# A change to a kernel

A Trainium2 kernel in raw Bass for eight cores. Each change is traced through the code before it is run; then its result is given, and at the end why.

## The inputs

From the reference program:

~~~python
D_MODEL = 1024
BATCH = 32
SEQ = 2048
DEPTH = 2
GRID_W = 64
CTX_LEN = 256
D_MIX = D_MODEL
EPS = 1e-6
HEAD_DIM = 64
ATT_HEADS = 8
ATT_KV_HEADS = 2
ATT_GROUP = ATT_HEADS // ATT_KV_HEADS
ATT_WIDTH = ATT_HEADS * HEAD_DIM
WINDOW = 128
ATT_BLOCK = 128
ROPE_BASE = 10000.0
GLA_HEADS = 4
GLA_DV = 64
GLA_DK = 32
GLA_WIDTH = GLA_HEADS * GLA_DV
GLA_GATE_RANK = 16
GLA_GATE_NORM = 16.0
GLA_CHUNK = 64
CONV_WIDTH = D_MIX - ATT_WIDTH - GLA_WIDTH
CONV_K = 3
N_EXPERTS = 16
N_GROUPS = 4
EXPERTS_PER_GROUP = N_EXPERTS // N_GROUPS
TOP_K = 2
D_EXPERT = D_MODEL // 2
IN_SIZES = (ATT_WIDTH, ATT_KV_HEADS * HEAD_DIM, ATT_KV_HEADS * HEAD_DIM,
            GLA_HEADS * GLA_DK, GLA_HEADS * GLA_DK, GLA_WIDTH, GLA_WIDTH, GLA_GATE_RANK, GLA_GATE_RANK,
            CONV_WIDTH, CONV_WIDTH, CONV_WIDTH)
N_IN = sum(IN_SIZES)
kernel_name = 'hybrid_dit_swa_gla_shortconv_grouped_moe'
def setup_inputs(seed: int = 0) -> dict:
    key = jax.random.key(seed)
    ks = jax.random.split(key, 22)
    def nrm(k, shape, scale):
        return jax.random.normal(k, shape, jnp.float32) * scale
    return {
        'x': nrm(ks[0], (BATCH, SEQ, D_MODEL), 1.0),
        'c': nrm(ks[1], (BATCH, D_MODEL), 1.0),
        'ctx': nrm(ks[2], (BATCH, CTX_LEN, D_MODEL), 1.0),
        'c_ctx': nrm(ks[3], (D_MODEL,), 1.0),
        'w_ada': nrm(ks[4], (DEPTH, D_MODEL, 6 * D_MODEL), 0.3 * D_MODEL ** -0.5),
        'b_ada': nrm(ks[5], (DEPTH, 6 * D_MODEL), 0.05),
        'norm_mix_g': 1.0 + nrm(ks[6], (DEPTH, D_MODEL), 0.05),
        'norm_ffn_g': 1.0 + nrm(ks[7], (DEPTH, D_MODEL), 0.05),
        'w_in': nrm(ks[8], (DEPTH, D_MODEL, N_IN), D_MODEL ** -0.5),
        'q_norm_g': 1.0 + nrm(ks[9], (DEPTH, HEAD_DIM), 0.05),
        'k_norm_g': 1.0 + nrm(ks[10], (DEPTH, HEAD_DIM), 0.05),
        'attn_sink': nrm(ks[11], (DEPTH, ATT_HEADS), 0.5),
        'gla_gate_w': nrm(ks[12], (DEPTH, 2, GLA_GATE_RANK, GLA_HEADS * GLA_DK), GLA_GATE_RANK ** -0.5),
        'gla_gate_b': nrm(ks[13], (DEPTH, 2, GLA_HEADS * GLA_DK), 0.1),
        'gla_norm_g': 1.0 + nrm(ks[14], (DEPTH, GLA_DV), 0.05),
        'conv_w': nrm(ks[15], (DEPTH, CONV_K, CONV_WIDTH), CONV_K ** -0.5),
        'w_out': nrm(ks[16], (DEPTH, D_MIX, D_MODEL), D_MIX ** -0.5),
        'w_router': nrm(ks[17], (D_MODEL, N_EXPERTS), D_MODEL ** -0.5),
        'b_router': nrm(ks[18], (N_EXPERTS,), 0.01),
        'w_gate_e': nrm(ks[19], (DEPTH, N_EXPERTS, D_MODEL, D_EXPERT), D_MODEL ** -0.5),
        'w_up_e': nrm(ks[20], (DEPTH, N_EXPERTS, D_MODEL, D_EXPERT), D_MODEL ** -0.5),
        'w_down_e': nrm(ks[21], (DEPTH, N_EXPERTS, D_EXPERT, D_MODEL), D_EXPERT ** -0.5),
    }
~~~

## The kernel

This version passes the check below. Parts that the changes do not touch are left out, as marked.

~~~python
import contextlib
import numpy as np
import concourse.bass as bass
import concourse.mybir as mybir
from concourse.bass_utils import run_bass_kernel_spmd
F32 = mybir.dt.float32
BF16 = mybir.dt.bfloat16
I32 = mybir.dt.int32
AF = mybir.ActivationFunctionType
ALU = mybir.AluOpType
AX = mybir.AxisListType
NCORES = 8
NB = 4
D = 1024
S = 2048
L = 256
T = L + S
NT = T // 128
BLKS = [(0, 256), (256, 768), (768, 1280), (1280, 1792), (1792, 2304)]
# ... lines 20 to 25 left out
HROWS = 16 * RM + TS
# ... lines 27 to 40 left out
    for (st, n) in free[:-1]:
# ... lines 42 to 53 left out
class V:
# ... lines 55 to 60 left out
    def re(self, pat, **kw):
        return V(self.ap.rearrange(pat, **kw), self.keys, self.excl)
    def bc(self, axis, shape):
        return V(self.ap.unsqueeze(axis).to_broadcast(list(shape)), self.keys, self.excl)
# ... lines 65 to 67 left out
    def __init__(self, ap, name, G, excl=False):
        self.ap = ap
        self.name = name
        self.G = G
# ... lines 72 to 75 left out
    def all(self):
        return V(self.ap, _auto_keys(self.name, self.ap, self.G), self.excl)
def DR(ap, keys=()):
    return V(ap, keys)
# ... lines 80 to 107 left out
class Prog:
    ENGS = ("pe", "act", "dve", "pool", "sp")
    def __init__(self, nc):
# ... lines 111 to 113 left out
        self.last_w = {}
# ... lines 115 to 119 left out
        self.nseq = 0
# ... lines 121 to 123 left out
    def sbuf(self, name, shape, dtype, G=1024):
        t = self.es.enter_context(self.nc.sbuf_tensor(name, list(shape), dtype))
        return T_(t[:], name, G)
    def psum(self, name, shape, dtype=F32, G=2048):
        t = self.es.enter_context(self.nc.psum_tensor(name, list(shape), dtype))
        return T_(t[:], name, G, excl=True)
# ... lines 130 to 134 left out
    def op(self, eng, fn, reads=(), writes=(), dma_tag=None, after=None, nbytes=0):
        self.seq.append(dict(eng=eng, fn=fn, reads=tuple(reads), writes=tuple(writes), dma_tag=dma_tag,
                             after=after, nbytes=nbytes))
        self.nseq += 1
        return self.nseq - 1
    def commit(self, o):
        eng, fn, reads, writes, dma_tag = o["eng"], o["fn"], o["reads"], o["writes"], o["dma_tag"]
        idx = len(self.ops)
# ... lines 143 to 149 stand in the diff
        for k in wk:
# ... lines 151 to 156 stand in the diff
            if Dd["dma_tag"] is not None:
                waits.append(("dma", Dd["dma_tag"], self.tag_cum[Dd["dma_tag"]]))
            else:
                if Dd["eng"] == eng and eng == "pe":
                    continue
                Dd["flag"] = True
                waits.append(("eng", Dd["eng"], d))
        if o["after"] is not None:
            d = self.place[o["after"]]
# ... lines 166 to 170 left out
        self.ops.append(dict(eng=eng, fn=fn, waits=waits, dma_tag=dma_tag, flag=False, count=None))
        wks = set(wk)
        for k in wks:
            self.last_w[k] = idx
            self.readers[k] = {}
        for k in rk:
# ... lines 177 to 181 left out
        eng = o["eng"]
# ... lines 183 to 197 left out
    def flush(self, inorder=False):
# ... lines 199 to 208 left out
        last_w = {}
        readers = {}
        for i, o in enumerate(ops):
            rk = [k for v in o["reads"] if not v.excl for k in v.keys]
            wk = [k for v in o["writes"] for k in v.keys] + [k for v in o["reads"] if v.excl for k in v.keys]
            deps = set()
# ... lines 215 to 257 left out
        while left:
# ... lines 259 to 269 left out
            while pend[e] and pend[e][0][0] <= t:
                _, i = hpop(pend[e])
                hpush(ready[e], (-prio[i], i))
            _, i = hpop(ready[e])
            left -= 1
            free[e] = t + cost[i]
            end = free[e]
            if ops[i]["dma_tag"] is not None:
                dma_free = max(dma_free, end + 1500.0) + ops[i]["nbytes"] / 180.0
                end = dma_free + 500.0
# ... lines 280 to 287 left out
        self.ops.append(dict(eng=eng, fn=None, waits=[("dma", tag, self.tag_cum[tag])], dma_tag=None,
                             flag=False, count=None))
    def dma(self, eng, out, in_, tag, after=None):
        return self.op(eng, lambda e: e.dma_start(out=out.ap, in_=in_.ap), reads=[in_], writes=[out], dma_tag=tag,
                       after=after, nbytes=_nbytes(in_.ap))
    def scatter(self, dst, idx, src, tag):
        return self.op("pool", lambda e: e.indirect_dma_start(
            out=dst.ap, out_offset=bass.IndirectOffsetOnAxis(ap=idx.ap, axis=0), in_=src.ap, in_offset=None),
            reads=[src, idx], writes=[dst], dma_tag=tag, nbytes=_nbytes(src.ap))
# ... lines 297 to 300 left out
    def mm(self, out, lhsT, rhs, start=True, stop=True):
        return self.op("pe", lambda e: e.matmul(out.ap, lhsT.ap, rhs.ap, start=start, stop=stop),
                       reads=[lhsT, rhs], writes=[out])
    def transpose(self, out, in_, ident):
        return self.op("pe", lambda e: e.transpose(out.ap, in_.ap, ident.ap), reads=[in_, ident], writes=[out])
    def act(self, out, in_, func, bias=None, scale=None):
        reads = [in_]
        kw = {}
        if bias is not None:
            if isinstance(bias, V):
                reads.append(bias)
                kw["bias"] = bias.ap
            else:
                kw["bias"] = bias
        if scale is not None:
            if isinstance(scale, V):
                reads.append(scale)
                kw["scale"] = scale.ap
            else:
                kw["scale"] = scale
        return self.op("act", lambda e: e.activation(out.ap, in_.ap, func, **kw), reads=reads, writes=[out])
    def tt(self, out, a, b, op, eng="dve"):
        return self.op(eng, lambda e: e.tensor_tensor(out.ap, a.ap, b.ap, op), reads=[a, b], writes=[out])
    def ts(self, out, a, s1, op0, s2=None, op1=None, eng="dve"):
        reads = [a]
        x1 = s1
        if isinstance(s1, V):
            reads.append(s1)
            x1 = s1.ap
        x2 = s2
        if isinstance(s2, V):
            reads.append(s2)
            x2 = s2.ap
        if op1 is None:
            return self.op(eng, lambda e: e.tensor_scalar(out.ap, a.ap, x1, None, op0), reads=reads, writes=[out])
        return self.op(eng, lambda e: e.tensor_scalar(out.ap, a.ap, x1, x2, op0, op1), reads=reads, writes=[out])
    def stt(self, out, a, s, b, op0, op1, eng="dve"):
        reads = [a, b]
        x = s
        if isinstance(s, V):
            reads.append(s)
            x = s.ap
        return self.op(eng, lambda e: e.scalar_tensor_tensor(out.ap, a.ap, x, b.ap, op0, op1),
                       reads=reads, writes=[out])
    def copy(self, out, in_, eng="dve"):
# ... lines 346 to 348 left out
    def memset(self, out, val, eng="dve"):
        return self.op(eng, lambda e: e.memset(out.ap, val), reads=[], writes=[out])
    def reduce(self, out, in_, op, eng="dve"):
# ... lines 352 to 398 left out
class Ring:
    def __init__(self, items):
        self.items = items
        self.i = 0
    def next(self):
        x = self.items[self.i % len(self.items)]
        self.i += 1
        return x
class Arena:
    def __init__(self, P, name, nbytes, G=1024):
        self.t = P.es.enter_context(P.nc.sbuf_tensor(name, [128, nbytes // 2], BF16))
        self.name = name
        self.G = G
        self.nbytes = nbytes
    def view(self, off, shape, dtype, parts=128):
        n = 1
        for s in shape:
            n *= s
        nb = n * _dsize(dtype)
        assert off % 4 == 0 and off + nb <= self.nbytes, (off, nb, self.nbytes)
        ap = self.t[0:parts, off // 2:(off + nb) // 2]
        if dtype != BF16:
            ap = ap.bitcast(dtype)
        if len(shape) == 2:
            ap = ap.rearrange("p (a b) -> p a b", a=shape[0])
        elif len(shape) == 3:
            ap = ap.rearrange("p (a b c) -> p a b c", a=shape[0], b=shape[1])
        elif len(shape) == 4:
            ap = ap.rearrange("p (a b c d) -> p a b c d", a=shape[0], b=shape[1], c=shape[2])
        return T_(ap, self.name, self.G)
class Sub:
# ... lines 430 to 433 left out
    def view(self, off, shape, dtype, parts=128):
        n = 1
        for s in shape:
            n *= s
        assert off + n * _dsize(dtype) <= self.nbytes, (off, shape)
        return self.arena.view(self.base + off, shape, dtype, parts)
class Alloc:
    def __init__(self, arena, base, limit):
        self.arena = arena
        self.at = base
        self.limit = limit
    def __call__(self, shape, dtype, align=32):
        n = _dsize(dtype)
        for s in shape:
            n *= s
        n = (n + align - 1) // align * align
        v = self.arena.view(self.at, shape, dtype)
        self.at += n
        assert self.at <= self.limit, (self.at, self.limit)
        return v
BIGB = 196096
def build_program(nb=NB, nlayers=2):
    nc = bass.Bass("TRN2", target_bir_lowering=False)
    P = Prog(nc)
    def din(name, shape, dt=F32):
        return nc.dram_tensor(name, list(shape), dt, kind="ExternalInput").ap()
    def dint(name, shape, dt):
        return nc.dram_tensor(name, list(shape), dt, kind="Internal").ap()
    xT_d = din("xT", [nb, 128, 8, T])
# ... lines 463 to 469 left out
    cos_d = din("cosT", [128, T])
    sin_d = din("sinT", [128, T])
# ... lines 472 to 488 left out
    tab_d = dint("tab", [HROWS, 1], I32)
# ... lines 490 to 495 left out
    cosb_d = dint("cosb", [128, T], BF16)
    sinb_d = dint("sinb", [128, T], BF16)
    BIG = Arena(P, "BIG", BIGB, G=256)
    HT = BIG.view(0, [8, T], BF16)
    YT0 = 36864
    YTA = BIG.view(YT0, [4, T], BF16)
    YTG = BIG.view(YT0 + 18432, [NT, 2, 128], BF16)
    OF = BIG.view(YT0 + 18432, [NT, 256], BF16)
    YTC = BIG.view(YT0 + 27648, [2, T], BF16)
    R0 = 73728
    IDENT = P.sbuf("IDENT", [128, 128], F32)
    CB16 = P.sbuf("CB16", [128, 8, 128], BF16, G=256)
    (C_ONES, C_LINC, C_USTR, C_UINC, C_LSTR, C_PERM, C_BD64, C_IDB) = range(8)
    SEL = P.sbuf("SEL", [128, 128], BF16)
    SELM = P.sbuf("SELM", [128, 4], F32)
    HMASK = P.sbuf("HMASK", [128, 8], F32)
    HM4 = P.sbuf("HM4", [128, 4], BF16)
    BDM = P.sbuf("BDM", [128, 256], BF16)
    MOD = P.sbuf("MOD", [128, 2, 48, 5], F32, G=64)
    GS = P.sbuf("GS", [128, 2, 2, 8, 5], F32, G=64)
    GN = P.sbuf("GN", [128, 2, 2, 8], F32, G=64)
    BADA = P.sbuf("BADA", [128, 2, 48], F32, G=64)
    CT = P.sbuf("CT", [128, 8, 5], F32)
    SC = P.sbuf("SC", [128, 8, 5], F32)
    QKG = P.sbuf("QKG", [128, 2, 2], F32)
    CW = P.sbuf("CW", [128, 2, 2, 3], F32)
    GNG = P.sbuf("GNG", [128, 2, 64], F32)
    WR32 = P.sbuf("WR32", [128, 8, 16], F32)
    BRT = P.sbuf("BRT", [128, 16], F32, G=64)
    SKE = P.sbuf("SKE", [128, 16], F32, G=64)
# ... lines 526 to 535 stand in the diff
    TOK = P.sbuf("TOK", [128, NT0], I32)
    K512, I17, I51, R51 = RC[:, 0:18], RC[:, 18:35], RC[:, 35:86], RC[:, 86:137]
    PCOL, W4, BINIT, TRI = RC[:, 137:138], RC[:, 138:142], RC[:, 142:159], RC[:, 160:449]
    PS = [P.psum("PS%d" % i, [128, 512], F32) for i in range(8)]
    PSH = [T_(PS[i].ap.bitcast(BF16), "PS%d" % i, 2048, excl=True) for i in range(8)]
# ... lines 541 to 546 left out
    P.dma("sp", HMASK.all(), DR(cst_d[:, 8, 0:8]), "c0")
    P.dma("pool", HM4.all(), DR(cst_d[:, 8, 2:6]), "c1")
# ... lines 549 to 559 left out
    P.dma("pool", TOK.all(), DR(tok_d[:, 0:NT0]), "c1")
    P.dma("pool", GWB.all(), DR(gw_d), "c1")
    P.flush()
    def precast(l, after=None):
        P.dma("pool", DR(wtmb_d[l], [("wtmb", l)]), DR(wtm_d[l]), "pt%d" % l, after=after)
        for n in (6, 7, 8, 11, 13, 9, 12, 14, 10, 0, 1, 4, 2, 3, 5):
            P.dma("pool", DR(wfmb_d[l, n], [("wfmb", l, n)]), DR(wfm_d[l, n].rearrange("p a b -> p (a b)")),
# ... lines 567 to 575 stand in the diff
                   [("tab0",)] + [("tab", c, k) for c in range(NT0) for k in range(2)]), ZT.all(), "c2")
    P.act(SKE.all(), SKE.all(), AF.Exp)
    P.act(SC.all(), CT.all(), AF.Exp, scale=-1.0)
    P.ts(SC.all(), SC.all(), 1.0, ALU.add)
# ... lines 580 to 592 stand in the diff
            if n in (15, 39):
                s = 0 if n == 15 else 1
                for c in range(8):
                    P.ts(GS[:, l, s, c, :], MOD[:, l, (3 * s + 1) * 8 + c, :], 1.0, ALU.add,
                         GN[:, l, s, c:c + 1], ALU.mult)
    def modv(l, kind, c, row):
        return MOD[:, l, kind * 8 + c, row:row + 1]
    casts = []
    cast_tags = Ring(["pc0", "pc1"])
    def queue_casts(l):
        for e in range(NEXP):
            r = slice(e * 128, (e + 1) * 128)
# ... lines 605 to 607 left out
    def emit_cast(after=None):
        if casts:
            o, i, key = casts.pop(0)
            P.dma("pool", DR(o, [key]), DR(i.rearrange("p a b -> p (a b)")), cast_tags.next(), after=after)
    A = Alloc(BIG, R0, BIGB)
    XB = [A([8, 512], F32) for _ in range(2)]
    WOUT = A([8, 1024], BF16)
    HF = Ring([A([512], F32) for _ in range(2)])
    TMW = Ring([A([512], F32) for _ in range(2)])
    H2 = A([8, 512], BF16)
    HK = Ring([(A([1024], BF16), "hk%d" % k) for k in range(2)])
    SQW = Ring([A([2, 512], BF16) for _ in range(2)])
    RSW = A([512], F32)
# ... lines 621 to 634 stand in the diff
        P.gather(ya.all(), DR(ys_d, ykeys), POSY[:, 0, c:c + 1], ta)
        P.gather(yb.all(), DR(ys_d, ykeys), POSY[:, 1, c:c + 1], tb)
        P.act(ya.all(), ya.all(), AF.Identity, scale=GATE[:, 0, c:c + 1], bias=0.0)
        P.stt(ya.all(), yb.all(), GATE[:, 1, c:c + 1], ya.all(), ALU.mult, ALU.add)
        return ya
# ... lines 640 to 643 left out
    def norm1(l, j, ykeys):
# ... lines 645 to 647 left out
        for hb in range(9):
            t0 = hb * 256
            row = 4 if hb == 0 else j
            x = XN[hb % 2]
            if l > 0:
                yas = [gather_y(j * NT + 2 * hb + q, YA, YB, ykeys) for q in range(2)]
                for c in range(8):
                    ps = tp.next()
                    for q in range(2):
                        P.transpose(ps[:, q * 128:(q + 1) * 128], yas[q][:, c * 128:(c + 1) * 128], IDENT.all())
                    P.stt(x[:, c, :], ps[:, 0:256], modv(l - 1, 5, c, row), x[:, c, :], ALU.mult, ALU.add)
                P.dma("sp", DR(xs_d[j, :, :, t0:t0 + 256], [("xs", j, hb)]), x.all(), "xns%d" % (hb % 2))
            for h in range(2):
                P.act(SQN[:, 4 * h:4 * h + 4, :], x[:, 4 * h:4 * h + 4, :], AF.Square)
            for c in range(8):
# ... lines 663 to 672 stand in the diff
        t0, t1 = BLKS[bi]
        src = xT_d if l == 0 else xs_d
        for c in range(0, 8, 2):
            P.dma("sp", XB[bi % 2][:, c:c + 2, 0:t1 - t0],
                  DR(src[j, :, c:c + 2, t0:t1], [("xs", j, h) for h in range(t0 // 256, t1 // 256)] if l else []),
                  "xb%d%d" % (bi % 2, c))
    def w_stage(l, j, blks, tiles):
        projps = Ring([PS[0], PS[1]])
        P.dma("sp", WOUT.all().re("p a b -> p (a b)"), DR(woutb_d[l], [("woutb", l)]), "wo")
        def part_a(bi):
            t0, t1 = BLKS[bi]
            n = t1 - t0
            row = 4 if bi == 0 else j
            x = XB[bi % 2]
            for d in range(8):
                ps = projps.next()
                for k in range(8):
                    if k < 4:
                        y = YTA[:, k, t0:t1]
                    elif k < 6:
                        y = YTG[:, t0 // 128:t1 // 128, k - 4, :]
                    else:
                        y = YTC[:, k - 6, t0:t1]
                    o = ps[:, 0:n]
# ... lines 697 to 702 left out
        def part_b(bi):
            t0, t1 = BLKS[bi]
            n = t1 - t0
            row = 4 if bi == 0 else j
# ... lines 707 to 714 left out
            for c in range(8):
                tm = TMW.next()
                hf = HF.next()
                P.stt(tm[:, 0:n], x[:, c, 0:n], GS[:, l, 1, c, row:row + 1], RSW[:, 0:n], ALU.mult, ALU.mult)
                P.act(H2[:, c, 0:n], tm[:, 0:n], AF.Identity, bias=modv(l, 3, c, row), scale=1.0)
                P.ts(hf[:, 0:n], tm[:, 0:n], modv(l, 3, c, row), ALU.add)
                P.mm(PS[3][0:16, 0:n], WR32[:, c, :], hf[:, 0:n], start=(c == 0), stop=(c == 7))
# ... lines 722 to 725 left out
            o = (t0 // 128) * 16
            P.tt(RT[0][:, o:o + nq * 16].re("p (q e) -> p q e", e=16),
                 PS[3][:, 0:nq * 16].re("p (q e) -> p q e", e=16), BRT.all().bc(1, [128, nq, 16]), ALU.add)
            for q in range(nq):
                i = t0 // 128 + q
# ... lines 731 to 734 left out
                r0 = (j * NT + i) * 128
                P.dma("sp", DR(hs_d[r0:r0 + 128, :], [("hs", j * NT + i)]), hk.all(), tag)
        w_load(l, j, blks[0])
        w_load(l, j, blks[1])
        part_a(blks[0])
        for n, bi in enumerate(blks):
            if n + 1 < len(blks):
                part_a(blks[n + 1])
# ... lines 743 to 749 stand in the diff
        n = nt * 16
        lo = i0 * 16
        def tk(k):
            return RT[k][:, lo:lo + n]
        def v3(x):
# ... lines 755 to 759 left out
        LG, EX, OH1, OH2, TA, TB = (tk(k) for k in range(6))
# ... lines 761 to 765 left out
        def first_max(oh, v, m):
            P.reduce(m, v4(v), ALU.max)
            P.tt(v4(TA), v4(v), m.bc(2, [128, ng, 4]), ALU.is_equal)
            P.tt(v4(TA), v4(TA), W4.bc(1, [128, ng, 4]), ALU.mult)
            P.reduce(GT_, v4(TA), ALU.max)
            P.tt(v4(oh), v4(TA), GT_.bc(2, [128, ng, 4]), ALU.is_equal)
        P.reduce(S1, v3(LG), ALU.max)
        P.tt(v3(EX), v3(LG), S1.bc(2, [128, nt, 16]), ALU.subtract)
# ... lines 774 to 785 left out
        P.tt(q3, t3, S2.bc(2, [128, nt, 4]), ALU.is_equal)
        P.tt(v4(OH1), v4(OH1), GQ_.bc(2, [128, ng, 4]), ALU.mult)
        P.tt(v4(OH2), v4(OH2), GQ_.bc(2, [128, ng, 4]), ALU.mult)
        ohb = OHB[:, lo:lo + n]
        P.tt(ohb, OH1, OH2, ALU.add)
        P.mm(PS[0][:, 0:n], cst(C_LSTR), ohb)
        P.mm(PS[1][:, 0:n], cst(C_ONES), ohb)
# ... lines 793 to 798 left out
        c0 = j * NT + i0
        P.tt(GATE[:, 0, c0:c0 + nt], S1, S3, ALU.mult)
        P.tt(GATE[:, 1, c0:c0 + nt], S2, S3, ALU.mult)
        for q in range(nt):
            qs = slice(q * 16, (q + 1) * 16)
            P.tt(TA[:, qs], PS[0][:, qs], BASE[:, 0:16], ALU.add)
            P.tt(BASE[:, 0:16], PS[1][:, qs], BASE[:, 0:16], ALU.add)
        for k, oh in ((0, OH1), (1, OH2)):
            P.tt(TB, oh, TA, ALU.mult)
            P.reduce(POSF[:, k, c0:c0 + nt], v3(TB), ALU.add)
            P.copy(POS[:, k, c0:c0 + nt], POSF[:, k, c0:c0 + nt])
# ... lines 810 to 858 stand in the diff
        return w
    def proj(w, bi, ps):
        t0, t1 = BLKS[bi]
        for k in range(8):
            P.mm(ps[:, 0:t1 - t0], w[:, k, :], HT[:, k, t0:t1], start=(k == 0), stop=(k == 7))
        return ps[:, 0:t1 - t0]
    def gla_thread(l, j, with_ctx_out):
        pr = Ring(PS[0:4])
        P.dma("sp", WTM.all(), DR(wtmb_d[l, :, :, 0:512], [("wtmb", l)]), "wtm")
# ... lines 868 to 870 left out
        w8 = load_wfm(l, 8, WFM1)
        for i in range(NT):
            ps = pr.next()
            for k in range(8):
                P.mm(ps.all(), HT[:, k, i * 128:(i + 1) * 128], WTM[:, k, :], start=(k == 0), stop=(k == 7))
            P.copy(VX[:, i, 1:4:2, :], ps[:, 0:128].re("p (a c) -> p a c", a=2), eng="act")
            P.copy(KV[:, i, :], ps[:, 128:512], eng="dve")
        w6 = load_wfm(l, 6, WFM1)
        tsl = [slice(t0 // 128, t1 // 128) for t0, t1 in BLKS]
        for bi in range(5):
            p = proj(w8, bi, pr.next())
            P.act(GLW[:, tsl[bi], :], p.re("p (a b) -> p a b", b=128), AF.Identity, bias=HMASK[:, 6:7], scale=1.0)
# ... lines 883 to 898 left out
        st = {}
# ... lines 900 to 902 left out
        st["sbf"] = sb0
        def geo(n):
# ... lines 905 to 907 left out
            return (lo, hi), dirs, slice(lo, hi + 1, hi - lo)
        def stage_b1(n):
            tl, dirs, sl = geo(n)
            for s in range(2):
                d = dirs[s]
                g = GALL[:, tl[s], d * 128:(d + 1) * 128]
                Mcum, Msuf = (C_LINC, C_USTR) if d == 0 else (C_UINC, C_LSTR)
                P.mm(PS[2][:, s * 256:s * 256 + 128], g, cst(Mcum))
                P.mm(PS[2][:, s * 256 + 128:s * 256 + 256], cst(Msuf), g)
            eb = EBS.next()
            p3 = PS[2].all().re("p (s c) -> p s c", s=2)
            P.act(eb.all(), p3, AF.Exp, scale=-1.0 / 16.0)
            need = with_ctx_out or n >= 2
            if need:
                P.act(ENB.all(), p3[:, :, 0:128], AF.Exp, scale=1.0 / 16.0)
            st[n] = [eb]
        def stage_b2(n):
# ... lines 925 to 948 stand in the diff
                P.stt(S32[:, d, :], S32[:, d, :], eb[:, s, tcol:tcol + 1], PS[2][:, s * 256:(s + 1) * 256],
                      ALU.mult, ALU.add)
            if need:
                for s in range(2):
                    Mmask = C_LINC if dirs[s] == 0 else C_USTR
                    P.tt(ATM[:, s, :, :], PS[s].all().re("p (h q) -> p h q", h=4),
                         cst(Mmask).bc(1, [128, 4, 128]), ALU.mult)
            sn = SBF.next()
            P.tt(sn.all(), S32.all(), BDM.all().bc(1, [128, 2, 256]), ALU.mult)
            st["old"] = st["sbf"]
            st["sbf"] = sn
        def stage_c2(n):
# ... lines 961 to 967 stand in the diff
                P.mm(PS[3][:, s * 256:(s + 1) * 256], qb[:, s, :], old[:, dirs[s], :], start=True, stop=False)
                for h in range(4):
                    P.mm(PS[3][:, s * 256 + h * 64:s * 256 + (h + 1) * 64], ATM[:, s, h, :],
                         KV[:, tl[s], 128 + h * 64:128 + (h + 1) * 64], start=False, stop=(h == 3))
            o3 = PS[3].all().re("p (s c) -> p s c", s=2)
            if not final:
                P.copy(OF[:, sl, :], o3, eng="act")
                return
            for s in range(2):
                for k in range(8):
                    P.mm(PS[0][:, s * 256:(s + 1) * 256], HT[:, k, tl[s] * 128:(tl[s] + 1) * 128], WRG[:, k, :],
                         start=(k == 0), stop=(k == 7))
# ... lines 980 to 986 stand in the diff
            P.reduce(ssh, q4, ALU.add)
            P.act(OER.all(), OER.all(), AF.Ln, bias=1.0, scale=1.0)
            P.act(ssh, ssh, AF.Ln, bias=EPS, scale=1.0 / 64)
            P.act(ssh, ssh, AF.Exp, scale=-0.5)
            P.act(OER.all(), OER.all(), AF.Exp, scale=-1.0)
            P.tt(o4, o4, ssh.bc(2, [128, 8, 64]), ALU.mult)
            P.tt(o4, o4, GNG[:, l, :].bc(1, [128, 8, 64]), ALU.mult)
            P.tt(OER.all(), OER.all(), r3, ALU.mult)
            P.tt(YBG.all(), OSUM.all(), OER.all(), ALU.mult)
# ... lines 996 to 999 left out
            P.copy(OF[:, sl, :], PSH[1][:, 0:512].re("p (s c) -> p s c", s=2), eng="act")
        stage_b1(0)
        stage_b2(0)
        for n in range(NT):
            stage_c1(n)
            if n + 1 < NT:
# ... lines 1006 to 1008 left out
    def conv_part(l, j, blks):
        pr = Ring(PS[4:8])
        a0 = BLKS[blks[0]][0]
        segs = [(a, b) for a, b in ((0, L), (L, T)) if b > a0]
# ... lines 1013 to 1022 stand in the diff
            for (a, b) in segs:
                P.ts(ACC[:, a:b], CC[:, a:b], CW[:, l, cc, 1:2], ALU.mult)
                P.stt(ACC[:, a + 1:b], CC[:, a:b - 1], CW[:, l, cc, 0:1], ACC[:, a + 1:b], ALU.mult, ALU.add)
                P.stt(ACC[:, a:b - 1], CC[:, a + 1:b], CW[:, l, cc, 2:3], ACC[:, a:b - 1], ALU.mult, ALU.add)
            for bi in blks:
# ... lines 1028 to 1034 stand in the diff
        def s1(it):
            which, bi = it
            if which not in wcur:
                wcur[which] = load_wfm(l, which, WFM2)
            ps = proj(wcur[which], bi, pr.next())
            n = BLKS[bi][1] - BLKS[bi][0]
            sqb = SQB.next()
            P.act(sqb[:, 0:n], ps, AF.Square)
            st[it] = [ps, sqb]
        def s2(it):
            which, bi = it
            n = BLKS[bi][1] - BLKS[bi][0]
            ps, sqb = st[it]
            ssp = PS[6]
            rq = RQ.next()
            qn = QN.next()
            g = 1 if which >= 4 else 0
            P.mm(ssp[:, 0:n], cst(C_BD64), sqb[:, 0:n])
            P.act(rq[:, 0:n], ssp[:, 0:n], AF.Ln, bias=EPS, scale=1.0 / 64)
            P.act(rq[:, 0:n], rq[:, 0:n], AF.Exp, scale=-0.5)
            P.stt(qn[:, 0:n], ps, QKG[:, l, g:g + 1], rq[:, 0:n], ALU.mult, ALU.mult)
            st[it] = qn
        def s3(it):
            which, bi = it
            t0, t1 = BLKS[bi]
            n = t1 - t0
# ... lines 1061 to 1077 stand in the diff
            if 0 <= n_ - 1 < len(items):
# ... lines 1079 to 1087 stand in the diff
            keys = [(0, None), (1, None)]
            if i >= 2:
                if i - 1 >= 2:
                    keys.append((i - 1, C_UINC))
                keys.append((i, None))
                if i + 1 < NT:
                    keys.append((i + 1, C_LINC))
            for ki, (kt, msk) in enumerate(keys):
                its.append((i, kt, msk, ki == 0, ki == len(keys) - 1))
        def q_of(i):
            return YTA[:, 2 * kv:2 * kv + 2, i * 128:(i + 1) * 128]
        def scores(it):
            i, kt, msk, first, lastk = it
# ... lines 1101 to 1107 stand in the diff
        for n_, it in enumerate(its):
            i, kt, msk, first, lastk = it
            s = s_next
            if n_ + 1 < len(its):
                s_next = scores(its[n_ + 1])
# ... lines 1113 to 1119 stand in the diff
                     cst(msk).bc(1, [128, 4, 128]), ALU.mult)
            vx = VX[:, kt, :, :].re("p a b -> p (a b)")
            c0 = 128 * kv
            P.mm(num[:, 0:256], vx[:, c0 + 64:c0 + 192], ex[:, 0:256], start=False, stop=False)
            P.mm(num[:, 256:512], vx[:, c0:c0 + 128], ex[:, 256:512], start=False, stop=lastk)
            if lastk:
                rd = RD.next()
                P.act(rd[0:64, :], num[64:128, 0:256], AF.Ln)
                P.act(rd[64:128, :], num[0:64, 256:512], AF.Ln)
                P.act(rd.all(), rd.all(), AF.Exp, scale=-1.0)
                for par in range(2):
                    ps_ = slice(par * 64, (par + 1) * 64)
                    P.tt(YTA[ps_, 2 * kv:2 * kv + 2, i * 128:(i + 1) * 128],
                         num[ps_, par * 256:(par + 1) * 256].re("p (c q) -> p c q", c=2),
                         rd[ps_, :].re("p (c q) -> p c q", c=2), ALU.mult)
    def att_thread(l, j, with_ctx_out):
        blks = allb if with_ctx_out else latb
        P.dma("sp", COS.all(), DR(cosb_d, [("cosb",)]), "tab_c")
        P.dma("sp", SIN.all(), DR(sinb_d, [("sinb",)]), "tab_s")
        def some_casts(n):
# ... lines 1140 to 1158 stand in the diff
        LO = H2[:, 1, :]
        for kv in range(2):
            for a in range(2):
                for b in range(2):
                    idx = 8 * l + 4 * kv + 2 * b + a
# ... lines 1164 to 1166 left out
            for a in range(2):
                sl = slice(a * 256, (a + 1) * 256)
                P.ts(ESK[:, kv, sl], HI[:, sl], SELM[:, 2 * a:2 * a + 1], ALU.mult)
                P.stt(ESK[:, kv, sl], LO[:, sl], SELM[:, 2 * a + 1:2 * a + 2], ESK[:, kv, sl], ALU.mult, ALU.add)
    def tile_list(ntl):
        A = Alloc(BIG, R0, BIGB)
# ... lines 1173 to 1175 left out
        BIGT = A([2 * NT0 * 15], F32)
        STEP = A([15], F32)
        TP = A([2 * NT0], F32)
        P.tt(CNT.all(), BASE.all(), BINIT, ALU.subtract)
        t3 = BIGT[:, 0:306].re("p (e k) -> p e k", e=17)
        P.tt(t3, CNT.all().bc(2, [128, 17, 18]), K512.bc(1, [128, 17, 18]), ALU.is_gt)
# ... lines 1182 to 1208 left out
        A = Alloc(BIG, 0, BIGB)
# ... lines 1210 to 1292 left out
    def final_combine(ykeys):
        A = Alloc(BIG, 0, BIGB)
# ... lines 1295 to 1300 left out
        def load(n):
            j, bi = items[n]
            x, k = XF.next()
            t0, t1 = BLKS[bi]
# ... lines 1305 to 1308 left out
        for n, (j, bi) in enumerate(items):
            t0, t1 = BLKS[bi]
            yas = [gather_y(j * NT + t0 // 128 + q, YAF, YBF, ykeys) for q in range(4)]
            x, k = xs.pop(n)
            for c in range(8):
                ps = tp.next()
                for q, ya in enumerate(yas):
                    P.transpose(ps[:, q * 128:(q + 1) * 128], ya[:, c * 128:(c + 1) * 128], IDENT.all())
                P.stt(x[:, c, :], ps.all(), modv(nlayers - 1, 5, c, j), x[:, c, :], ALU.mult, ALU.add)
            if n + 2 < len(items):
                load(n + 2)
            P.dma("sp", DR(out_d[j, :, :, t0 - L:t1 - L]), x.all(), "xout%d" % k)
# ... lines 1321 to 1324 left out
    ntls = [(2 * nb * n - 16) // TS + 16 for n in (T, S)]
    for l in range(nlayers):
        last = l == nlayers - 1
        blks = latb if last else allb
        tiles = list(range(2 if last else 0, NT))
        yk = [("y", i) for i in range(ntls[l - 1])] if l else []
        queue_casts(l)
# ... lines 1332 to 1338 stand in the diff
        for j in range(nb):
            gla_thread(l, j, not last)
            att_thread(l, j, not last)
            w_stage(l, j, blks, tiles)
            if l == 0:
                rest = [(0, n) for n in range(40, 48)] + [(k, n) for k in range(1, nlayers) for n in range(48)]
                per = -(-len(rest) // nb)
                for k, n in rest[j * per:(j + 1) * per]:
                    ada(k, [n], [WA2[n % 2]], [PS[5 + n % 2]])
            if j + 1 < nb:
# ... lines 1349 to 1353 left out
        moe_phase(l, ntls[l], [("hs", j * NT + i) for j in range(nb) for i in tiles],
                  [("tab", j * NT + i, k) for j in range(nb) for i in tiles for k in range(2)] + [("tab0",)])
        P.flush(inorder=True)
# ... lines 1357 to 1476 left out
def _prep_core(inp, b0, nb):
# ... lines 1478 to 1482 left out
    cc = np.asarray(inp["c"], dtype=np.float32)[b0:b0 + nb]
# ... lines 1484 to 1504 left out
~~~

## The check

Each version is built for the chip and then run in the instruction-level simulator with its race detector on. The run must end, and the outputs must be finite and agree with the reference within bounds. A version can fail by a data race, a semaphore race, a deadlock, NaN or inf, wrong values, a read of memory that it has not written, or a refusal by the build. The simulator fills memory that was never written with NaN and refuses most reads of bytes that still belong to an earlier tile. The race detector takes semaphore waits and drains, with what follows from them, as order. Queue order serves between TensorE's matmuls and transposes, except in the row-tile case below; on another engine it does not order a compute instruction's write after an earlier compute instruction's read, whatever the distance. It also counts as data races, when nothing orders them, two engines on one PSUM bank and 32-partition quadrant, reads included; two matmuls from different row tiles of one tiling mode into one bank and quadrant; and two Pool instructions in which different Q7 cores both read or both write the same 16 partitions, the cores being counted from each operand's start partition. A wait on an engine's compute instruction covers its earlier compute instructions. Most reads of SBUF or PSUM bytes last written under another tensor's name are refused, padding included.

## Change 1, to the kernel above

~~~diff
--- before.py
+++ after.py
@@ -143,7 +143,7 @@
         rk = [k for v in reads if not v.excl for k in v.keys]
         wk = [k for v in writes for k in v.keys] + [k for v in reads if v.excl for k in v.keys]
         deps = set()
-        for k in rk + wk:
+        for k in rk:
             w = self.last_w.get(k)
             if w is not None:
                 deps.add(w)
@@ -151,6 +151,8 @@
             r = self.readers.get(k)
             if r:
                 deps.update(r.values())
+            elif k in self.last_w:
+                deps.add(self.last_w[k])
         waits = []
         for d in deps:
             Dd = self.ops[d]
@@ -526,10 +528,10 @@
     ESK = P.sbuf("ESK", [128, 2, 512], BF16)
     GWB = P.sbuf("GWB", [128, 2, 256], BF16)
     NT0 = nb * NT
-    POS = P.sbuf("POS", [128, 2, NT0], I32, G=64)
-    POSF = P.sbuf("POSF", [128, 2, NT0], F32, G=64)
-    POSY = P.sbuf("POSY", [128, 2, NT0], I32, G=64)
-    GATE = P.sbuf("GATE", [128, 2, NT0], F32, G=64)
+    POS = P.sbuf("POS", [128, 2, NT0], I32, G=4)
+    POSF = P.sbuf("POSF", [128, 2, NT0], F32, G=4)
+    POSY = P.sbuf("POSY", [128, 2, NT0], I32, G=4)
+    GATE = P.sbuf("GATE", [128, 2, NT0], F32, G=4)
     BASE = P.sbuf("BASE", [128, 17], F32)
     IDX = P.sbuf("IDX", [128, 2, 51], I32, G=512)
     RC = P.sbuf("RC", [128, 452], F32)
@@ -567,9 +569,6 @@
                   ("pr%d" % n) if l == 0 else "prx", after=after)
         P.dma("pool", DR(woutb_d[l], [("woutb", l)]), DR(wout_d[l].rearrange("p a b -> p (a b)")), "pw%d" % l,
               after=after)
-    precast(0)
-    P.dma("pool", DR(cosb_d, [("cosb",)]), DR(cos_d), "pcs")
-    P.dma("pool", DR(sinb_d, [("sinb",)]), DR(sin_d), "pcs")
     ZT = BIG.view(YT0 + 28672, [HROWS // 128], I32)
     P.memset(ZT.all(), 0)
     P.dma("sp", DR(tab_d.rearrange("(p n) d -> p (n d)", p=128),
@@ -580,13 +579,18 @@
     P.recip(SC.all(), SC.all())
     P.tt(SC.all(), SC.all(), CT.all(), ALU.mult)
     WA = [(BIG.view(YT0 + i * 4096, [8, 128], F32), "wa%d" % i) for i in range(7)]
-    def ada(l, chunks, bufs, banks):
+    def ada(l, chunks, bufs, banks, cast_at=None):
         war = Ring(bufs)
         pr = Ring(banks)
         for n in chunks:
             w, tag = war.next()
             P.dma("sp", w.all(), DR(wada_d[l, n]), tag)
             ps = pr.next()
+            if n == cast_at:
+                k0 = P.nseq - 1 - 3
+                precast(0, k0)
+                P.dma("pool", DR(cosb_d, [("cosb",)]), DR(cos_d), "pcs", after=k0)
+                P.dma("pool", DR(sinb_d, [("sinb",)]), DR(sin_d), "pcs", after=k0)
             for k in range(8):
                 P.mm(ps[:, 0:5], w[:, k, :], SC[:, k, :], start=(k == 0), stop=(k == 7))
             P.act(MOD[:, l, n, :], ps[:, 0:5], AF.Identity, bias=BADA[:, l, n:n + 1], scale=1.0)
@@ -621,14 +625,16 @@
     LGT = RSW
     RT = [A([288], F32) for _ in range(6)] + [A([72], F32) for _ in range(5)] + [A([NT], F32) for _ in range(3)]
     OHB = A([288], BF16)
+    assert A.at <= BIGB - 33792
+    A.at = BIGB - 33792
     XN = [A([8, 256], F32) for _ in range(2)]
+    YAO = A.at
     YA = Ring([(A([1024], F32), "ya%d" % k) for k in range(2)])
     YBO = A.at
     YB = Ring([(A([1024], F32), "yb%d" % k) for k in range(2)])
-    WA2 = [(BIG.view(YBO - 8192 + k * 4096, [8, 128], F32), "wy%d" % k) for k in range(2)]
+    WA2 = [(BIG.view(YAO + k * 4096, [8, 128], F32), "wy%d" % k) for k in range(2)]
     SQN = BIG.view(YBO, [8, 256], BF16)
     RSN = A([256], F32)
-    TMN = Ring([A([256], F32) for _ in range(2)])
     def gather_y(c, yar, ybr, ykeys):
         ya, ta = yar.next()
         yb, tb = ybr.next()
@@ -663,10 +669,12 @@
                 P.mm(PS[4][:, 0:256], cst(C_ONES), SQN[:, c, :], start=(c == 0), stop=(c == 7))
             P.act(RSN.all(), PS[4][:, 0:256], AF.Ln, bias=EPS, scale=1.0 / D)
             P.act(RSN.all(), RSN.all(), AF.Exp, scale=-0.5)
-            for c in range(8):
-                tm = TMN.next()
-                P.stt(tm.all(), x[:, c, :], GS[:, l, 0, c, row:row + 1], RSN.all(), ALU.mult, ALU.mult)
-                P.act(HT[:, c, t0:t0 + 256], tm.all(), AF.Identity, bias=modv(l, 0, c, row), scale=1.0)
+            for h in range(2):
+                hs = slice(4 * h, 4 * h + 4)
+                P.tt(x[:, hs, :], x[:, hs, :], RSN.all().bc(1, [128, 4, 256]), ALU.mult)
+                for c in range(4 * h, 4 * h + 4):
+                    P.act(HT[:, c, t0:t0 + 256], x[:, c, :], AF.Identity, bias=modv(l, 0, c, row),
+                          scale=GS[:, l, 0, c, row:row + 1])
             if hb + 2 < 9:
                 n1_load(l, j, hb + 2)
     def w_load(l, j, bi):
@@ -743,7 +751,9 @@
             part_b(bi)
             if n + 2 < len(blks):
                 w_load(l, j, blks[n + 2])
-        route(l, j, tiles)
+            if j == nb - 1 and n == len(blks) - 3:
+                route(l, j, [i for i in tiles if i * 128 < BLKS[bi][1]])
+        route(l, j, [i for i in tiles if i * 128 >= BLKS[blks[-3]][1]] if j == nb - 1 else tiles)
     def route(l, j, tiles):
         nt = len(tiles)
         i0 = tiles[0]
@@ -810,49 +820,62 @@
         for i in tiles:
             c = j * NT + i
             for k in range(2):
-                P.scatter(DR(tab_d, [("tab", c, k)]), POS[:, k, c:c + 1], TOK[:, c:c + 1], "tab%d" % k)
+                P.scatter(DR(tab_d, [("tab", c, k)]), POS[:, k, c:c + 1], TOK[:, c:c + 1], "tab%d%d" % (l, k))
     A = Alloc(BIG, R0, BIGB)
+    COS = A([T], BF16)
+    SIN = A([T], BF16)
+    CC = BIG.view(R0, [T], F32)
+    a2 = A.at
+    SQB = Ring([A([512], BF16) for _ in range(2)])
+    QN = Ring([A([512], BF16) for _ in range(2)])
+    RQ = Ring([A([512], F32) for _ in range(2)])
+    TQ1 = A([512], F32)
+    TQ2 = A([512], F32)
+    KN = A([512], BF16)
+    end = A.at
+    A.at = a2
+    ACC = A([T], F32)
+    A.at = a2
+    EX0 = Ring([A([512], BF16) for _ in range(4)])
+    RD0 = Ring([A([256], F32) for _ in range(2)])
+    A.at = end
+    WFM1 = Ring([(A([8, 128], BF16), "wfa%d" % k) for k in range(2)])
+    WFM2 = Ring([(A([8, 128], BF16), "wfb%d" % k) for k in range(2)])
+    KM = [A([2, T], BF16) for _ in range(2)]
+    g1 = A.at
+    GALL = A([NT, 256], BF16)
+    g2 = A.at
+    GLW = A([NT, 128], BF16)
+    E1 = Ring([A([512], F32) for _ in range(2)])
+    end = A.at
+    A.at = g2
+    SETS = Ring([(A([2, 128], BF16), A([2, 128], BF16), A([2, 4, 128], BF16)) for _ in range(2)])
+    ATM = A([2, 4, 128], BF16)
+    KBF = A([2, 128], BF16)
+    assert A.at <= end
+    A.at = end
     GQ = A([NT, 128], BF16)
     GK = A([NT, 128], BF16)
-    KV = A([NT, 384], BF16)
-    GALL = A([NT, 256], BF16)
     WRG = A([8, 256], BF16)
-    g2 = A.at
-    WTM = A([8, 512], BF16)
-    GLW = A([NT, 128], BF16)
-    E1 = Ring([A([512], F32) for _ in range(2)])
-    A.at = g2
-    EBS = Ring([A([2, 256], F32) for _ in range(2)])
     ENB = A([2, 128], F32)
-    KBF = A([2, 128], BF16)
-    SETS = Ring([(A([2, 128], BF16), A([2, 128], BF16), A([2, 4, 128], BF16)) for _ in range(2)])
-    ATM = A([2, 4, 128], BF16)
     S32 = A([2, 256], F32)
     SBF = Ring([A([2, 256], BF16) for _ in range(2)])
-    OSUM = A([2, 256], F32)
-    OSQ = A([2, 256], F32)
     OER = A([2, 256], F32)
     YBG = A([2, 256], BF16)
     SSH = A([2, 4], F32)
-    COS = A([T], BF16)
-    SIN = A([T], BF16)
+    KV = A([NT, 384], BF16)
     VX = A([NT, 5, 64], BF16)
-    WFM1 = Ring([(A([8, 128], BF16), "wfa%d" % k) for k in range(2)])
-    WFM2 = Ring([(A([8, 128], BF16), "wfb%d" % k) for k in range(3)])
-    KM = A([2, T], BF16)
-    a2 = A.at
-    SQB = Ring([A([512], BF16) for _ in range(2)])
-    QN = Ring([A([512], BF16) for _ in range(2)])
-    KN = Ring([A([512], BF16) for _ in range(2)])
-    RQ = Ring([A([512], F32) for _ in range(2)])
-    TQ1 = Ring([A([512], F32) for _ in range(2)])
-    TQ2 = Ring([A([512], F32) for _ in range(2)])
-    A.at = a2
-    CC = A([T], F32)
-    ACC = A([T], F32)
-    A.at = a2
-    EX_ = Ring([A([512], BF16) for _ in range(4)])
-    RD = Ring([A([256], F32) for _ in range(2)])
+    wt = A.at
+    WTM = A([8, 512], BF16)
+    end = A.at
+    A.at = wt
+    EBS = Ring([A([2, 256], F32) for _ in range(2)])
+    OSUM = A([2, 256], F32)
+    OSQ = A([2, 256], F32)
+    assert A.at <= end
+    A1 = Alloc(BIG, g1, BIGB)
+    EX1 = Ring([A1([512], BF16) for _ in range(4)])
+    RD1 = Ring([A1([256], F32) for _ in range(2)])
     def load_wfm(l, ch, ring):
         w, tag = ring.next()
         P.dma("sp", w.all().re("p a b -> p (a b)"), DR(wfmb_d[l, ch], [("wfmb", l, ch)]), tag)
@@ -925,24 +948,25 @@
             tl, dirs, sl = geo(n)
             need = with_ctx_out or n >= 2
             eb = st[n][0]
-            qb, kd, kb4 = SETS.next()
+            qb, kd, qb4 = SETS.next()
+            kb = KBF
             P.tt(kd.all(), KV[:, sl, 0:128], eb[:, :, 128:256], ALU.mult)
             if need:
                 P.tt(qb.all(), GQ[:, sl, :], eb[:, :, 0:128], ALU.mult)
-                P.tt(KBF.all(), GK[:, sl, :], ENB.all(), ALU.mult)
+                P.tt(kb.all(), GK[:, sl, :], ENB.all(), ALU.mult)
                 for s in range(2):
-                    P.tt(kb4[:, s, :, :], KBF[:, s, :].bc(1, [128, 4, 128]), HM4.all().bc(2, [128, 4, 128]), ALU.mult)
-            st[n] += [qb, kd, kb4]
+                    P.tt(qb4[:, s, :, :], qb[:, s, :].bc(1, [128, 4, 128]), HM4.all().bc(2, [128, 4, 128]), ALU.mult,
+                         eng="pool")
+            st[n] += [qb, kd, qb4, kb]
         def stage_c1(n):
             tl, dirs, sl = geo(n)
             need = with_ctx_out or n >= 2
-            eb, qb, kd, kb4 = st[n]
+            eb, qb, kd, qb4, kb = st[n]
             for s in range(2):
                 P.mm(PS[2][:, s * 256:(s + 1) * 256], kd[:, s, :], KV[:, tl[s], 128:384])
             if need:
                 for s in range(2):
-                    for h in range(4):
-                        P.mm(PS[s][:, h * 128:(h + 1) * 128], kb4[:, s, h, :], qb[:, s, :])
+                    P.mm(PS[s].all(), kb[:, s, :], qb4[:, s, :, :].re("p h q -> p (h q)"))
             for s in range(2):
                 d = dirs[s]
                 tcol = 127 if d == 0 else 0
@@ -961,7 +985,7 @@
             tl, dirs, sl = geo(n)
             if not (with_ctx_out or n >= 2):
                 return
-            eb, qb, kd, kb4 = st.pop(n)
+            eb, qb, kd, qb4, kb = st.pop(n)
             final = n == 1 or n >= 10
             old = st["old"]
             for s in range(2):
@@ -980,7 +1004,7 @@
             P.tt(OSUM.all(), o3, OF[:, sl, :], ALU.add)
             r3 = PS[0].all().re("p (s c) -> p s c", s=2)
             P.act(OER.all(), r3, AF.Exp, scale=-1.0)
-            P.tt(OSQ.all(), OSUM.all(), OSUM.all(), ALU.mult)
+            P.act(OSQ.all(), OSUM.all(), AF.Square)
             ssh = SSH.all().re("p s h -> p (s h)")
             q4 = OSQ.all().re("p s (h e) -> p (s h) e", h=4)
             o4 = OSUM.all().re("p s (h e) -> p (s h) e", h=4)
@@ -1013,10 +1037,10 @@
         for cc in range(2):
             w = load_wfm(l, 11 + cc, WFM2)
             w2 = load_wfm(l, 13 + cc, WFM2)
-            w3 = load_wfm(l, 9 + cc, WFM2)
             for bi in blks:
                 t0, t1 = BLKS[bi]
                 P.copy(CC[:, t0:t1], proj(w, bi, pr.next()), eng="act")
+            w3 = load_wfm(l, 9 + cc, WFM2)
             for bi in blks:
                 t0, t1 = BLKS[bi]
                 P.tt(CC[:, t0:t1], proj(w2, bi, pr.next()), CC[:, t0:t1], ALU.mult)
@@ -1028,7 +1052,7 @@
                 t0, t1 = BLKS[bi]
                 P.tt(YTC[:, cc, t0:t1], proj(w3, bi, pr.next()), ACC[:, t0:t1], ALU.mult)
     def attn_proj(l, j, kv, blks):
-        pr = Ring([PS[4], PS[5]])
+        pr = Ring(PS[4:6])
         items = [(which, bi) for which in (2 * kv, 2 * kv + 1, 4 + kv) for bi in (blks if which < 4 else range(5))]
         wcur = {}
         st = {}
@@ -1061,17 +1085,17 @@
             qn = st.pop(it)
             rtp = PS[7]
             P.mm(rtp[:, 0:n], cst(C_PERM), qn[:, 0:n])
-            t1_ = TQ1.next()
-            t2_ = TQ2.next()
+            t1_ = TQ1
+            t2_ = TQ2
             P.tt(t1_[:, 0:n], qn[:, 0:n], COS[:, t0:t1], ALU.mult)
             P.tt(t2_[:, 0:n], rtp[:, 0:n], SIN[:, t0:t1], ALU.mult)
             if which < 4:
                 P.tt(YTA[:, which, t0:t1], t1_[:, 0:n], t2_[:, 0:n], ALU.add)
             else:
-                kn = KN.next()
+                kn = KN
                 P.tt(kn[:, 0:n], t1_[:, 0:n], t2_[:, 0:n], ALU.add)
-                P.ts(KM[:, 0, t0:t1], kn[:, 0:n], HMASK[:, 0:1], ALU.mult)
-                P.ts(KM[:, 1, t0:t1], kn[:, 0:n], HMASK[:, 1:2], ALU.mult)
+                P.ts(KM[kv][:, 0, t0:t1], kn[:, 0:n], HMASK[:, 0:1], ALU.mult)
+                P.ts(KM[kv][:, 1, t0:t1], kn[:, 0:n], HMASK[:, 1:2], ALU.mult)
         for n_ in range(len(items) + 2):
             if n_ < len(items):
                 s1(items[n_])
@@ -1079,9 +1103,9 @@
                 s2(items[n_ - 1])
             if 0 <= n_ - 2 < len(items):
                 s3(items[n_ - 2])
-    def attn_loop(l, j, kv, with_ctx_out):
-        stps = Ring([PS[4], PS[5]])
-        numr = Ring([PS[6], PS[7]])
+    def attn_loop(l, j, kv, with_ctx_out, ps, EX, RD):
+        stps = Ring(ps[0:2])
+        numr = Ring(ps[2:4])
         QT = YTA[:, 2 * kv:2 * kv + 2, :]
         its = []
         for i in list(range(2, NT)) + ([0, 1] if with_ctx_out else []):
@@ -1101,7 +1125,7 @@
             s = stps.next()
             for par in range(2):
                 P.mm(s[:, par * 256:(par + 1) * 256].re("p (c q) -> p c q", c=2),
-                     KM[:, par, kt * 128:(kt + 1) * 128], q_of(i))
+                     KM[kv][:, par, kt * 128:(kt + 1) * 128], q_of(i))
             return s
         num = None
         s_next = scores(its[0])
@@ -1113,7 +1137,7 @@
             if first:
                 num = numr.next()
                 P.mm(num.all(), SEL.all(), ESK[:, kv, :], start=True, stop=False)
-            ex = EX_.next()
+            ex = EX.next()
             P.act(ex.all(), s.all(), AF.Exp, scale=0.125)
             if msk is not None:
                 P.tt(ex.all().re("p (h q) -> p h q", h=4), ex.all().re("p (h q) -> p h q", h=4),
@@ -1140,19 +1164,18 @@
             k = P.nseq - 1
             for _ in range(n):
                 emit_cast(k)
-        conv_part(l, j, blks)
-        some_casts(4)
         attn_proj(l, j, 0, blks)
         k0 = P.nseq - 1
-        some_casts(2)
+        some_casts(3)
         if l + 1 < nlayers and j == nb // 2:
             precast(l + 1, k0)
-        attn_loop(l, j, 0, with_ctx_out)
-        some_casts(2)
         attn_proj(l, j, 1, blks)
-        some_casts(2)
-        attn_loop(l, j, 1, with_ctx_out)
-        some_casts(2)
+        some_casts(3)
+        attn_loop(l, j, 0, with_ctx_out, PS[4:8], EX0, RD0)
+        some_casts(3)
+        conv_part(l, j, blks)
+        some_casts(3)
+        attn_loop(l, j, 1, with_ctx_out, PS[0:4], EX1, RD1)
     def sink_setup(l):
         E32 = XB[0][:, 0, :]
         HI = H2[:, 0, :]
@@ -1332,7 +1355,7 @@
         P.copy(BASE.all(), BINIT)
         sink_setup(l)
         if l == 0:
-            ada(0, range(16), WA, [PS[0], PS[1]])
+            ada(0, range(16), WA, [PS[0], PS[1]], 8)
         norm1(l, 0, yk)
         if l == 0:
             ada(0, range(16, 40), WA, [PS[0], PS[1]])
~~~

### Trace

Step 1. Hunks in order.
- `commit`: a write waits on the readers since the last write if there are any, otherwise on the last writer.
- POS, POSF, POSY and GATE get 4-byte keys instead of 64-byte ones.
- `precast(0)` and the cosb/sinb casts move from startup into `ada` at chunk 8, with `after=k0`.
- The W-stage allocator jumps to BIGB-33792 before XN. WA2 sits at YAO and TMN is removed.
- `norm1` scales x in place and applies GS on ScalarE.
- `route` is split in two for the last j. Scatter tags become `"tab%d%d"`.
- The mixer layout is rebuilt: CC overlays COS/SIN, EX1/RD1 overlay GALL, there are two KMs, WFM2 has 2 slots, and KN/TQ1/TQ2 are single.
- GLA masks q (on Pool) instead of k, with one 512-wide matmul per s. OSQ moves to ScalarE.
- `w3` is loaded later. The att_thread order changes, and attention for kv=1 uses PS[0:4].
- `ada` gets `cast_at` 8.

Step 2. Does dropping the last-writer wait lose an order? For a key k, `self.readers[k] = {}` runs at each write, so every entry in r is a read committed after the last write. Each such read took `for k in rk: w = self.last_w.get(k)` and waits on that writer. The chain is writer, reader, new writer. The only skipped wait is PE on PE, and TensorE writes only PSUM. PSUM views are `excl`, so their reads go into wk, readers stay empty, and the `elif` takes last_w as before. For in-place operands the key is also in rk, so last_w is still waited on. A later writer waits on a DMA reader's tag, at `tag_cum`. The order holds by transitivity.

Step 3. The 4-byte keys. Elements are 4 bytes, so each column owns its key. Scatter reads `POS[:, k, c:c + 1]` and route writes `c0:c0+nt`, which are exact columns. What disappears is only a wait between different columns. Layer 1's POS writes find layer 0 scatters as readers and wait on tags tab00/tab01. Those tags take no more DMAs after layer 0, so no later increment can meet that wait. The table readers of layer 0 likewise wait on the full count.

Step 4. The moved casts. At n=8 the last op appended is the chunk 8 DMA (index nseq-1). Going back: act of chunk 7, mm k=7, mm k=6. So k0 is a TensorE matmul, earlier in the sequence and in the same flush. The readers of wtmb, wfmb, woutb and cosb are in gla_thread, att_thread and w_stage, all after `ada(0, range(16), ..., 8)`. Chunk 8 is in range(16), so the casts run once. The handling of `after` past `self.place` is left out, but it already took engine ops.

Step 5. W-stage space in bytes. R0=73728; XB 32768 to 106496; WOUT to 122880; HF to 126976; TMW to 131072; H2 to 139264; HK to 143360; SQW to 147456; RSW to 149504; RT 6912+1440+288 to 158144; OHB to 158720. The assert needs ≤162304, which is met. XN to 178688 (YAO); YA to 186880; YB to 195072; RSN to 196096, exactly BIGB, and the test is `<=`. WA2 covers YAO..186880, the same place as YBO-8192.

Step 6. Mixer space. COS and SIN to 82944; CC is 9216 bytes from R0, ending at 82944. SQB, QN, RQ, TQ1, TQ2 and KN end at 96256; ACC ends at 92160, RD0 at 89088. WFM1 to 100352; WFM2 to 104448; KM to 122880 (g1); GALL to 132096 (g2); GLW and E1 to 140800. SETS 6144, ATM 2048 and KBF 512 also end at 140800, so the assert holds. GQ, GK to 150016; WRG 154112; ENB 155136; S32 157184; SBF 159232; OER 161280; YBG 162304; SSH 162336; KV 176160; VX 187680; WTM 195872. EBS, OSUM and OSQ end at 195872. It fits.

Step 7. Do the overlays corrupt live data? Every view carries the name "BIG" and 256-byte keys, so order follows program order.
- CC kills COS/SIN, but both attn_proj calls come before conv_part, and the next j reloads them.
- ACC and EX0 overwrite SQB/QN/RQ after both projections have used them.
- EX1/RD1 (122880..129024) lie in GALL, whose reads are in gla_thread, emitted earlier.
- ATM, KBF and SETS overlay GLW/E1, used only in the gate phase, going by the printed part.
- VX's ones must be refilled per j. The filling line is left out, but the old VX (144416..155936) already overlapped SQW, so it had to be refilled there as well.

Step 8. norm1. Before: x·GS·RSN, then plus bias. Now x·RSN in place, then ACT scale GS and the same bias: the same function. For l>0 the `xs_d` store reads x first, and the in-place write waits on that DMA as a reader. The W stage reloads from DRAM, so the altered x is not reused. The scale is a `[128,1]` fp32 operand, a form `gather_y` uses.

Step 9. GLA. Old score: sum over dk of k·HM4[h]·q. New: `kb[:, s, :]` against `qb4` viewed [128, 512], columns h*128+q, with the mask on q: the same sum and the same layout, 512 fp32 being one bank. c2 still uses unmasked `qb`. st[n] has five entries and both unpackings take five. KBF is single: n=0 is written in b2(0) and read in c1(0); b2(1) comes after c1(0), and so on to n=17. The Pool ops read qb and HM4 and write qb4, all bf16 SBUF from partition 0, with no PSUM. Each Q7 core stays on its own 16 partitions, as the Trainium skill's GPSIMD page maps them. The Pool op waits on DVE for qb, and PE waits on Pool for qb4, through keys.

Step 10. WFM2 with 2 slots. Conv: w takes slot a, w2 slot b, and w3 takes slot a after w's projections; the next w takes b after w2's last use, and the next w2 takes a after w3's last use. attn_proj goes through `which` in order, so the third load replaces a finished one. The single TQ1, TQ2 and KN are consumed within one s3. KM[kv] keeps both kv, which is needed because projection 1 now precedes loop 0.

Step 11. PSUM for loop 1. PS[0:2] hold scores and PS[2:4] num. GLA and the W stage share these banks under exclusive keys, so two engines on one bank are ordered. Each num group starts with one start=True matmul over all 512 columns, alone in its bank until its reads.

Step 12. Route split. The allb definition is left out, but conv_part's `a0 = BLKS[blks[0]][0]` with segs `b > a0` needs block 0 first; the list is taken as ascending. Layer 0: n=2, bi=2, end 1280, tiles 0..9 after part_b(2); then 10..17. Layer 1: n=1, bi=2, tiles 2..9, then 10..17. RT[0] is written at `o=(t0//128)*16` and read at `lo=i0*16`. BASE advances in the same tile order, so the positions are unchanged. PS[0]/PS[1] alternate with part_a under keys.

Step 13. Casts: 4+2+2+2+2=12 before, 3·4=12 now. Tags: two more tab tags, one fewer wfb.

Step 14. No fault followed from the printed lines. The riskiest place is the thinner wait set, closed by `for k in rk: w = self.last_w.get(k)`, which makes every reader carry its writer. Next is EX1 over GALL, closed by the shared "BIG" keys. What remains is unseen code: the scheduler, the reader bookkeeping and the VX fill. The forecast is a pass.

Verdict before the run: it passes the check (chance of passing: 85 in 100).

### Result

The version passed the check. It also gave the right result on a Trainium2 chip.

## Why change 1 passed

A near version was refused by the build:

~~~text
AssertionError: (187680, 8192, 195072)
  line 1513, in kernel: _CACHE["nc"] = build_program(NB, 2)[0]
  line 867, in build_program: WTM = A([8, 512], BF16)
  line 450, in __call__: v = self.arena.view(self.at, shape, dtype)
  line 418, in view: assert off % 4 == 0 and off + nb <= self.nbytes, (off, nb, self.nbytes)
~~~

From that version to this one (the hunks that bear on the fault; 5 others are left out):

~~~diff
--- before.py
+++ after.py
@@ -452,5 +454,5 @@
         assert self.at <= self.limit, (self.at, self.limit)
         return v
-BIGB = 195072
+BIGB = 196096
 def build_program(nb=NB, nlayers=2):
     nc = bass.Bass("TRN2", target_bir_lowering=False)
@@ -850,4 +852,5 @@
     SETS = Ring([(A([2, 128], BF16), A([2, 128], BF16), A([2, 4, 128], BF16)) for _ in range(2)])
     ATM = A([2, 4, 128], BF16)
+    KBF = A([2, 128], BF16)
     assert A.at <= end
     A.at = end
@@ -861,5 +864,4 @@
     YBG = A([2, 256], BF16)
     SSH = A([2, 4], F32)
-    KBF = Ring([P.sbuf("KBF%d" % k, [128, 2, 128], BF16, G=512) for k in range(2)])
     KV = A([NT, 384], BF16)
     VX = A([NT, 5, 64], BF16)
@@ -948,5 +950,5 @@
             eb = st[n][0]
             qb, kd, qb4 = SETS.next()
-            kb = KBF.next()
+            kb = KBF
             P.tt(kd.all(), KV[:, sl, 0:128], eb[:, :, 128:256], ALU.mult)
             if need:
~~~

The tightest place is the new mixer layout. After `VX` the offset is 187680, and `WTM = A([8, 512], BF16)` needs 8192 bytes, so it ends at 195872. `BIGB = 196096` admits that with 224 bytes to spare; the W stage's last buffers are anchored to the arena's end by `A.at = BIGB - 33792`, so `RSN` ends at 196096 and that stage's 3584 spare bytes lie before `XN`.

The rule is in the code: `off + nb <= self.nbytes` in `view`. The near version's message `(187680, 8192, 195072)` is the same offset and size against a smaller arena, 800 bytes short.

The differing lines explain the smaller arena. There `KBF` was a `Ring` of two `P.sbuf` tensors of 512 bytes each, 1024 bytes outside `BIG`, and `BIGB` was 1024 lower. In this version one `KBF = A([2, 128], BF16)` fills the gap between SETS plus ATM (8192 bytes) and GLW plus E1 (8704 bytes), exactly 512, so `assert A.at <= end` holds with equality at 140800, WTM's offset does not move, and the arena keeps its 196096 bytes.

One buffer suffices: only `stage_b2(0)` precedes the loop, whose first call is `stage_c1(n)`, so each `kb` is read before the next is written, and the "BIG" keys enforce it. The near version was not run beyond its build.

The trace in hindsight. The forecast was right. Step 6 decided it: its sums, recounted, reach 187680 for `VX` and 195872 for `WTM`, under 196096, and 140800 for `KBF`, equal to `end`. Step 5's 196096 for `RSN` also recounts. Step 9's order of `stage_b2(1)` after `stage_c1(0)` follows from the printed loop although the lines after `if n + 1 < NT:` are left out. Steps 4, 7 and 12 rested partly on left-out lines: the handling of `after`, the filling of VX's ones, and the contents of `allb`. The pass in the simulator and the right result on a chip settle those doubts for this version, as well as step 14's about the thinner wait set. Step 14 named that wait set as the riskiest place and did not mention the space margin.

To carry over. When a change re-lays an arena by hand, add every offset in bytes up to the arena's limit, including small scratch buffers moved in or out of it, and check that a buffer cut from a ring to one copy is read before its next write.
